# A change to a kernel

A Trainium2 kernel in raw Bass. Each change is traced through the code before it is run; then its result is given, and at the end why.

## The inputs

From the reference program:

~~~python
D_MODEL = 1024
BATCH = 1
SEQ = 512
DEPTH = 2
GLA_HEADS = 4
GLA_DK = 64
GLA_DV = 128
GLA_GATE_RANK = 16
GLA_GATE_TAU = 16.0
GLA_CHUNK = 64
ATT_HEADS = 8
ATT_HD = 64
DILATED_BRANCHES = ((128, 1), (512, 4), (2048, 16))
GLA_QK_W = GLA_HEADS * GLA_DK
GLA_V_W = GLA_HEADS * GLA_DV
ATT_W = ATT_HEADS * ATT_HD
AB_IN_W = 2 * GLA_QK_W + 2 * GLA_V_W + GLA_GATE_RANK + 3 * ATT_W
AB_OUT_W = GLA_V_W + ATT_W
D_RNN = 1024
RNN_BLOCKS = 8
RNN_BLOCK_W = D_RNN // RNN_BLOCKS
CONV_W = 4
LRU_C = 8.0
PEER_HEADS = 8
PEER_NKEYS = 128
PEER_EXPERTS = PEER_NKEYS * PEER_NKEYS
PEER_DQ = 256
PEER_TOPK = 16
PEER_BLOCK = 128
NORM_EPS = 1e-6
N_EVEN = (DEPTH + 1) // 2
N_ODD = DEPTH // 2
kernel_name = "hybrid_gla_dilated_rglru_peer"
_drawn_inputs = setup_inputs
def setup_inputs(seed: int = 0) -> dict:
    key = jax.random.key(seed)
    ks = jax.random.split(key, 24)
    nrm = jax.random.normal
    D = D_MODEL
    lru_u = jax.random.uniform(ks[14], (N_ODD, D_RNN), minval=0.9, maxval=0.999)
    lru_a = lru_u ** (1.0 / LRU_C)
    return {
        "x": nrm(ks[0], (BATCH, SEQ, D), jnp.float32),
        "mix_norm": 1.0 + 0.02 * nrm(ks[1], (DEPTH, D)),
        "ffn_norm": 1.0 + 0.02 * nrm(ks[2], (DEPTH, D)),
        "ab_w_in": nrm(ks[3], (N_EVEN, D, AB_IN_W)) * D ** -0.5,
        "gla_w_alpha": nrm(ks[4], (N_EVEN, GLA_GATE_RANK, GLA_QK_W)) * GLA_GATE_RANK ** -0.5,
        "gla_b_alpha": 0.1 * nrm(ks[5], (N_EVEN, GLA_QK_W)),
        "gla_head_gain": 1.0 + 0.02 * nrm(ks[6], (N_EVEN, GLA_V_W)),
        "ab_w_out": nrm(ks[7], (N_EVEN, AB_OUT_W, D)) * AB_OUT_W ** -0.5,
        "c_w_in": nrm(ks[8], (N_ODD, D, 2 * D_RNN)) * D ** -0.5,
        "c_conv_w": nrm(ks[9], (N_ODD, CONV_W, D_RNN)) * CONV_W ** -0.5,
        "c_conv_b": 0.02 * nrm(ks[10], (N_ODD, D_RNN)),
        "c_w_rgate": nrm(ks[11], (N_ODD, RNN_BLOCKS, RNN_BLOCK_W, RNN_BLOCK_W)) * RNN_BLOCK_W ** -0.5,
        "c_b_rgate": 0.02 * nrm(ks[12], (N_ODD, D_RNN)),
        "c_w_igate": nrm(ks[13], (N_ODD, RNN_BLOCKS, RNN_BLOCK_W, RNN_BLOCK_W)) * RNN_BLOCK_W ** -0.5,
        "c_b_igate": 0.02 * nrm(ks[15], (N_ODD, D_RNN)),
        "c_lambda": jnp.log(lru_a) - jnp.log1p(-lru_a),
        "c_w_out": nrm(ks[16], (N_ODD, D_RNN, D)) * D_RNN ** -0.5,
        "peer_w_query": nrm(ks[17], (DEPTH, D, PEER_HEADS * PEER_DQ)) * D ** -0.5,
        "peer_sub_keys": nrm(ks[18], (DEPTH, PEER_HEADS, 2, PEER_NKEYS, PEER_DQ // 2)) * (PEER_DQ // 2) ** -0.5,
        "peer_u": nrm(ks[19], (DEPTH, PEER_EXPERTS, D)) * D ** -0.5,
        "peer_v": nrm(ks[20], (DEPTH, PEER_EXPERTS, D)) * (PEER_HEADS * PEER_TOPK) ** -0.5,
        "final_norm": 1.0 + 0.02 * nrm(ks[21], (D,)),
    }
def setup_inputs(seed=0):
    import zlib
    import numpy as np
    out = dict(_drawn_inputs(seed))
    spreads = {}
    factors = {'ffn_norm': 6.536,
     'gla_b_alpha': 2.842,
     'gla_head_gain': 5.704,
     'c_b_rgate': 64.0,
     'c_b_igate': 39.407,
     'final_norm': 7.54}
    for name, (base, spread) in spreads.items():
        noise = np.random.default_rng([zlib.crc32(name.encode()), seed]).standard_normal(out[name].shape)
        drawn = base * np.exp(spread * noise) if base else spread * noise
        out[name] = __import__('jax').numpy.asarray(drawn.astype(out[name].dtype))
    for name, factor in factors.items():
        out[name] = (out[name] * factor).astype(out[name].dtype)
    return out
~~~

## The kernel

This version passes the check below. Parts that the changes do not touch are left out, as marked.

~~~python
import math
from contextlib import ExitStack
import numpy as np
import concourse.bass as bass
from concourse import mybir
F32 = mybir.dt.float32
I32 = mybir.dt.int32
U32 = mybir.dt.uint32
ALU = mybir.AluOpType
ACT = mybir.ActivationFunctionType
AX = mybir.AxisListType
P = 128
D = 1024
KD = D // P
T = 512
NT = T // P
EPS = 1e-6
BC = 256
GH, GDK, GDV, GRANK, GCHUNK = 4, 64, 128, 16, 64
GPAIRS = GH * GDK // P
GV_W = GH * GDV
GATE_TAU = 16.0
AH, AHD = 8, 64
BRANCHES = ((128, 1), (512, 4), (2048, 16))
RT = D // P
CONV = 4
LRU_C = 8.0
PH, PK, NKEYS = 8, 16, 128
# ... lines 29 to 39 left out
NCAND = _at
class Scope:
    def __init__(self, nc, name):
        self.nc, self.name, self.stack = nc, name, ExitStack()
# ... lines 44 to 48 left out
    def sb(self, name, shape, dt=F32):
        return self.stack.enter_context(self.nc.sbuf_tensor(f"{self.name}_{name}", shape, dt))
    def at(self, name, place, shape, dt=F32):
# ... lines 52 to 58 left out
ROOM = 48312
BUFS = 9
HALF = T // 2
GROUP = 32
QUADS = P // GROUP
class Room:
    def __init__(self, nc, s, words):
        self.s, self.words, self.next = s, words, 0
        self.base = nc.lookup_mloc(s.sb("room", [P, words])).addr
# ... lines 68 to 70 left out
    def sb(self, name, shape, dt=F32):
        first = self.next
        self.next = first + -(-math.prod(shape[1:]) // 8) * 8
        return self.part(name, first, shape, dt)
class Choice:
    PAIRS = PH // 2
    def __init__(self, nc, s, consts, scores, bank, room):
        self.nc, self.iota, self.scores = nc, consts["iota"], scores
        self.ci = bank[:, 4, 0:PH * NCAND].rearrange("p (h n) -> p h n", h=PH)
        self.at = bank[:, 4, PH * NCAND:PH * NCAND + NCAND]
# ... lines 81 to 111 left out
        for values, copy, best, at in lists:
# ... lines 113 to 117 left out
        for _, copy, best, at in lists:
# ... lines 119 to 131 left out
        for src, dst in ((tv, self.cv), (tf, self.ci)):
# ... lines 133 to 143 left out
    def numbers(self, dve, p, h0):
        nc = self.nc
        at = self.at.unsqueeze(1).to_broadcast([P, PK, NCAND])
# ... lines 147 to 165 left out
    def pair(self, dve, p, g):
        nc, heads, halves = self.nc, slice(2 * g, 2 * g + 2), slice(4 * g, 4 * g + 4)
# ... lines 168 to 171 left out
        for src, dst in ((tv, self.cv), (tf, self.ci)):
# ... lines 173 to 196 left out
class Experts:
    ORDER = [GROUP * j + q for q in range(GROUP) for j in range(QUADS)]
    def __init__(self, nc, s, choice, A, consts, bank, resid, scale, gain_rows, ring, lhs, room):
        self.nc, self.choice, self.ident, self.ps, self.resid, self.scale = nc, choice, consts["ident"], bank, resid, scale
        self.u, self.v, self.gain, self.ring, self.lhs = (A["u0"], A["u1"]), (A["v0"], A["v1"]), gain_rows, ring, lhs
        self.bufs = len(ring)
        self.hid = room.sb("hid", [P, HK])
        self.act_out = room.sb("act_out", [P, HK])
        self.idT = room.sb("id_by_slot", [P, 2, P], I32)
        (self.gain_in, self.cleared, self.x_there, self.dotted, self.gelued, self.weighed, self.turned, self.placed, self.id_turned,
         self.ids, self.v_done, self.added) = (s.sem(f"e_{x}") for x in (
             "gain_in", "cleared", "x_there", "dotted", "gelued", "weighed", "turned", "placed", "id_turned", "ids", "v_done", "added"))
        self.landed = [s.sem(f"landed{k}") for k in range(self.bufs)]
# ... lines 210 to 288 left out
class Weights:
    def __init__(self, nc, s, bufs, bank):
        self.nc, self.bufs, self.ps = nc, bufs, bank
        self.count = len(bufs)
        self.used, self.taken = s.sem("w_used"), s.sem("w_taken")
        self.loaded = [s.sem(f"w_loaded{k}") for k in range(self.count)]
# ... lines 295 to 298 left out
    PIECES = 2 * KD
    def product(self, pe, b, xT, by_row, pieces=range(PIECES)):
        nc = self.nc
        w = self.bufs[b % self.count].rearrange("p (k c) -> p k c", k=KD)
        for n in pieces:
            a, d = divmod(n, KD)
            out, cols = self.ps[:, b % 2, a * HALF:(a + 1) * HALF], slice(a * P, (a + 1) * P)
# ... lines 306 to 317 left out
class Norms:
    def __init__(self, nc, s, resid, gains, ident, bank):
        self.nc, self.resid, self.gains, self.ident, self.ps = nc, resid, gains, ident, bank
        self.ss, self.ms, self.root, self.rs = (s.sb(f"n_{x}", [P, 8, 2]) for x in ("ss", "ms", "root", "rs"))
        self.squared, self.mean, self.rooted, self.scaled, self.normed, self.turned, self.x_there = (
            s.sem(f"n_{x}") for x in ("squared", "mean", "rooted", "scaled", "normed", "turned", "x_there"))
# ... lines 324 to 326 left out
    def scale(self, act, n, rows):
# ... lines 328 to 337 left out
    def gain(self, act, n, xT, d, b):
        act.wait_ge(self.turned, 4 * n + d // 2 + 1)
        self.nc.scalar.activation(xT[:, d], self.ps[:, b, (d % 2) * HALF:(d % 2 + 1) * HALF], ACT.Copy,
                                  scale=self.gains[:, 2 * (n % 2) + n // 4, d:d + 1]).then_inc(self.x_there, 1)
# ... lines 342 to 344 left out
    def mean_dve(self, dve, n):
        dve.wait_ge(self.squared, 2 * n + 2)
        self.nc.vector.tensor_scalar(self.ms[:, n], self.ss[:, n], 1.0 / D, EPS, ALU.mult, ALU.add).then_inc(self.mean, 1)
# ... lines 348 to 350 left out
    def turn(self, pe, n, rows):
        for t in range(2):
            pe.wait_ge(self.normed, n + t + 1)
            for d in range(KD):
                at = (d % 2) * HALF + t * P
                last = self.nc.tensor.transpose(self.ps[:, d // 2, at:at + P], rows[:, t, d * P:(d + 1) * P], self.ident[:])
                if t == 1 and d % 2 == 1:
                    last.then_inc(self.turned, 1)
    def turn_sums(self, pe, n, i):
        if i >= 2:
            pe.wait_ge(self.x_there, KD * n + 2 * (i - 1))
        for d in (2 * i, 2 * i + 1):
            for t in range(2):
                at = (d % 2) * HALF + t * P
                last = self.nc.tensor.transpose(self.ps[:, 2 + i % 2, at:at + P], self.resid[:, 2 * (n // 2 % 2) + t, d * P:(d + 1) * P], self.ident[:])
        last.then_inc(self.turned, 1)
class Tail:
    def __init__(self, nc, s, A, layer, out_blocks, firsts, weights, norms, bank, resid, scores, keys, q, rows, xT, choice):
        self.nc, self.layer, self.firsts, self.w, self.norms, self.ps, self.resid = nc, layer, firsts, weights, norms, bank, resid
        self.out_blocks, self.query_blocks, self.keys_dram = out_blocks, A["w_query"][layer], A["keysT"][layer]
        self.scores, self.keys, self.q, self.rows, self.xT, self.choice = scores, keys, q, rows, xT, choice
        self.keys_in, self.s_done, self.s_taken = (s.sem(f"t{layer}_{x}") for x in ("keys_in", "s_done", "s_taken"))
# ... lines 373 to 381 left out
    def act_norm(self, act, hf):
        for d in range(KD):
            self.norms.gain(act, self.n(hf), self.xT, d, 2 + d // 2 % 2)
        act.wait_ge(self.w.taken, self.firsts[hf] + 4)
# ... lines 386 to 388 left out
    def act_query(self, act, hf, blocks=range(PH)):
        for i in blocks:
# ... lines 391 to 394 left out
            self.nc.scalar.activation(self.q[:, m % 2], self.w.result(b), ACT.Copy).then_inc(self.w.taken, 1)
# ... lines 396 to 399 left out
    def act_scores(self, act, hf, i):
# ... lines 401 to 406 left out
        for t in range(2):
            last = self.nc.scalar.activation(self.scores[:, 2 * hf + t, 2 * i:2 * i + 2].rearrange("p o c -> p (o c)"),
                                             self.ps[:, 2 + m % 2, t * 2 * NKEYS:(t + 1) * 2 * NKEYS], ACT.Copy,
                                             scale=self.norms.rs[:, self.n(hf), t:t + 1])
        last.then_inc(self.s_taken, 1)
    def out_dve(self, dve, hf, i):
# ... lines 413 to 415 left out
        self.nc.vector.tensor_tensor(out, self.w.result(b), out, ALU.add).then_inc(self.w.taken, 1)
# ... lines 417 to 421 left out
    def pe_turn(self, pe, hf, i):
        pe.wait_ge(self.w.taken, self.firsts[hf] + i + 1)
        self.norms.turn_sums(pe, self.n(hf), i)
    def pe_query(self, pe, hf, i):
        if i == 0:
            pe.wait_ge(self.norms.x_there, KD * (self.n(hf) + 1))
# ... lines 428 to 435 left out
    def pe_scores(self, pe, hf, i):
        m = hf * PH + i
        pe.wait_ge(self.w.taken, self.firsts[hf] + 4 + i + 1)
# ... lines 439 to 442 left out
        for t in range(2):
            for o in range(2):
                at = (2 * t + o) * NKEYS
                last = self.nc.tensor.matmul(self.ps[:, 2 + m % 2, at:at + NKEYS], self.q[:, m % 2, o, t * P:(t + 1) * P],
                                             self.keys[:, (2 * i + o) * NKEYS:(2 * i + o + 1) * NKEYS], start=True, stop=True)
        last.then_inc(self.s_done, 1)
# ... lines 449 to 460 stand in the diff
        self.gg = place("gla_gate", 4096, [P, 2, GV_W])
        self.glr = place("gate_rank", 5120, [P, HALF])
        self.aq = place("att_q", 5376, [P, AH // 2, HALF])
        self.ak = place("att_k", 6400, [P, AH // 2, T])
        self.av = place("att_v", 8448, [P, NT, AH * AHD])
# ... lines 466 to 474 left out
        self.rows = own("rows", 0, [P, 2, D])
        self.zt, self.e, self.ln, self.b, self.qd, self.ki, self.ke = (own(f"gla_{x}", 512 * k, [P, M, HALF]) for k, x in enumerate((
            "z", "e", "ln", "b", "qd", "ki", "ke")))
# ... lines 478 to 485 stand in the diff
        names = ("consts ranked glr z_done zb absd ed lnd scand expd ended eke_d ke_there k_turned rows_there dec_there a_done masked kv_done "
                 "states o_done o_taken silu ssd rooted gla_done chain bias0 bias1 qk_done biased neg prob p_turned kept av_done recip av_taken "
# ... lines 488 to 493 left out
        self.bias_in = (self.bias0, self.bias1)
# ... lines 495 to 500 left out
    def sp_constants(self, sp):
        A = self.A
        for dst, src in ((self.scan_mask[:], A["scan_mask"].partition_broadcast(P)), (self.causal[:], A["causal"]), (self.w_alpha[:], A["w_alpha"]),
                         (self.head_gain[:], A["head_gain"].partition_broadcast(P)), (self.w_rank[:], A["w_glr"]), (self.b_alpha[:], A["b_alpha"])):
            sp.dma_start(dst, src).then_inc(self.consts, 16)
# ... lines 506 to 522 stand in the diff
            last = self.nc.tensor.matmul(self.ps[0:GRANK, 4, 0:HALF], self.w_rank[:, d], self.xT[:, d], start=d == 0, stop=d == KD - 1)
        last.then_inc(self.ranked, 1)
    def z_pe(self, pe, g):
        pe.wait_ge(self.glr_there, g + 1)
        if g:
            pe.wait_ge(self.w.taken, self.FIRST[g] + self.IN)
# ... lines 529 to 532 left out
    def gla_scores_pe(self, pe, g, t):
        if t == 0:
            pe.wait_ge(self.dec_there, g + 1)
        else:
            pe.wait_ge(self.masked, 2 * g + t)
        for h in range(GH):
            m, r = h // 2, slice(GDK * (h % 2), GDK * (h % 2) + GDK)
            last = self.nc.tensor.matmul(self.ps[:, self.A_BANK[g][h % 2], m * P:(m + 1) * P], self.ki[g][r, m, t * P:(t + 1) * P],
                                         self.qd[g][r, m, t * P:(t + 1) * P], start=True, stop=True)
        last.then_inc(self.a_done, 1)
    def gla_turn_pe(self, pe, g):
        pe.wait_ge(self.ke_there, g + 1)
        for m in range(GPAIRS):
            for t in range(2):
                at = (m * 2 + t) * P
                last = self.nc.tensor.transpose(self.ps[:, self.T_BANK[g], at:at + P], self.ke[g][:, m, t * P:(t + 1) * P], self.ident[:])
# ... lines 549 to 554 stand in the diff
                m, hh = h // 2, h % 2
                at = m * HALF + t * GDV
                last = self.nc.tensor.matmul(self.ps[GDK * hh:GDK * hh + GDK, self.KV_BANK[g][c % 2], at:at + GDV],
                                             self.keN[g][r, t, m, GDK * hh:GDK * hh + GDK],
                                             self.gv[r, t, h * GDV:(h + 1) * GDV], start=True, stop=True)
        last.then_inc(self.kv_done, 1)
    def gla_out_pe(self, pe, g, t):
# ... lines 562 to 566 left out
        for h in range(GH):
            m, hh = h // 2, h % 2
            r, cols, o = slice(GDK * hh, GDK * hh + GDK), slice(m * GDV, (m + 1) * GDV), self.O_BANK[g][hh]
            last = self.nc.tensor.matmul(self.ps[:, o, cols], self.att[:, t, h], self.gv[:, t, h * GDV:(h + 1) * GDV], start=True, stop=False)
            for c in (2 * t, 2 * t + 1):
                half = GCHUNK * (c % 2)
                last = self.nc.tensor.matmul(self.ps[half:half + GCHUNK, o, cols], self.qd[g][r, m, c * GCHUNK:(c + 1) * GCHUNK],
                                             self.state[r, m, c], start=False, stop=True)
# ... lines 575 to 617 stand in the diff
        pe.wait_ge(self.m_there, 4 * (g + 1))
# ... lines 619 to 628 stand in the diff
        self.nc.scalar.activation(self.glr[0:GRANK], self.ps[0:GRANK, 4, 0:HALF], ACT.Copy).then_inc(self.glr_there, 1)
    def gla_logs_act(self, act, g):
        nc = self.nc
        act.wait_ge(self.zb, g + 1)
        nc.scalar.activation(self.e[g][:], self.zt[g][:], ACT.Abs).then_inc(self.absd, 1)
        act.wait_ge(self.absd, g + 1)
        nc.scalar.activation(self.ln[g][:], self.e[g][:], ACT.Exp, scale=-1.0).then_inc(self.ed, 1)
        act.wait_ge(self.ed, g + 1)
        nc.scalar.activation(self.e[g][:], self.ln[g][:], ACT.Ln, bias=1.0).then_inc(self.lnd, 1)
    def gla_decays_act(self, act, g):
        nc = self.nc
        act.wait_ge(self.scand, GPAIRS * (g + 1))
        nc.scalar.activation(self.e[g][:], self.b[g][:], ACT.Exp, scale=1.0 / GATE_TAU).then_inc(self.expd, 1)
        nc.scalar.activation(self.ln[g][:], self.b[g][:], ACT.Exp, scale=-1.0 / GATE_TAU).then_inc(self.expd, 1)
        act.wait_ge(self.ended, g + 1)
        nc.scalar.activation(self.zt[g][:], self.zt[g][:], ACT.Exp, scale=1.0 / GATE_TAU).then_inc(self.eke_d, 1)
    def gla_rows_act(self, act, g):
# ... lines 646 to 656 stand in the diff
        ins.then_inc(self.o_taken, 1)
    def gla_root_act(self, act, g):
# ... lines 659 to 676 stand in the diff
            self.nc.scalar.activation(self.mixT[g][:, 2 * k:2 * k + 2], self.ps[:, k].rearrange("p (a t) -> p a t", a=2),
                                      ACT.Copy).then_inc(self.m_there, 1)
# ... lines 679 to 698 left out
        end = bc[:, :, GCHUNK - 1:GCHUNK].to_broadcast([P, GPAIRS * 4, GCHUNK])
        nc.vector.tensor_tensor(z[:].rearrange("p m (n c) -> p (m n) c", c=GCHUNK), end, bc, ALU.subtract).then_inc(self.ended, 1)
# ... lines 701 to 706 stand in the diff
        nc.vector.tensor_tensor(self.ke[g][:], self.qk[:, M:2 * M], self.zt[g][:], ALU.mult).then_inc(self.ke_there, 1)
    def gla_mask_dve(self, dve, g, t):
        dve.wait_ge(self.a_done, 2 * g + t + 1)
        lo = self.A_BANK[g][0]
        self.nc.vector.copy_predicated(self.att[:, t].rearrange("p (m a) i -> p a m i", a=2), self.causal[:].rearrange("p (a m i) -> p a m i", a=2, m=GPAIRS),
                                       self.ps[:, lo:lo + 2, 0:GPAIRS * P].rearrange("p a (m i) -> p a m i", i=P)).then_inc(self.masked, 1)
    def gla_states_dve(self, dve, g):
# ... lines 714 to 716 left out
        for c in range(chunks):
            for m in range(GPAIRS):
                at = m * HALF + c // 2 * GDV
# ... lines 720 to 725 left out
    def gla_gate_dve(self, dve, g):
        nc, sg = self.nc, self.sg[g][:]
        dve.wait_ge(self.silu, g + 1)
# ... lines 729 to 735 stand in the diff
        nc.vector.tensor_scalar(self.ss[:], self.ss[:], 1.0 / GDV, EPS, ALU.mult, ALU.add).then_inc(self.ssd, 1)
        self.link(dve, nc.vector.tensor_tensor(o, o, self.sg[g][:], ALU.mult))
# ... lines 738 to 744 stand in the diff
        nc, scale = self.nc, float(AHD) ** -0.5
        if u < 2 * AH:
            h, tl, t, x = self.unit(g, u)
            w = (t + 1) * P
            dve.wait_ge(self.bias_in[h % 2], 16 * (g * AH // 2 + h // 2 + 1))
# ... lines 750 to 768 stand in the diff
    FIRST = (48, 68)
    def __init__(self, nc, s, A, weights, norms, tail, bank, xT, xb, gb, xc, ig, av, rows, wr, wi, experts):
        self.nc, self.A, self.w, self.norms, self.tail, self.ps, self.xT, self.xb, self.gb, self.xc = nc, A, weights, norms, tail, bank, xT, xb, gb, xc
        self.ig, self.av, self.rg, self.rows, self.wr, self.wi, self.experts = ig, av, gb, rows, wr, wi, experts
        self.cw, self.vec, self.sp8 = s.sb("conv_w", [P, RT, CONV]), s.sb("vec", [P, 4, RT]), s.sb("sp8", [P, 8, RT])
        self.hc = s.sb("h_carry", [P, RT])
        self.hx = s.sb("h_first", [P, RT])
        self.mid = bank[:, 2:4].rearrange("p b (a t) -> p (b a) t", a=2)
        (self.loaded, self.chain, self.conved, self.carried, self.g_done, self.gated, self.exps, self.lam_abs, self.lam_exp, self.sp_there,
         self.q_there, self.q_rooted, self.y_there, self.a_squared, self.bent, self.mid_read) = (s.sem(f"rec_{x}") for x in (
             "loaded", "chain", "conved", "carried", "g_done", "gated", "exps", "lam_abs", "lam_exp", "sp_there", "q_there", "q_rooted", "y_there",
             "a_squared", "bent", "mid_read"))
        self.links = 0
# ... lines 782 to 786 left out
    def sp_constants(self, sp):
        A = self.A
        for dst, src in ((self.wr[:], A["w_rgate"]), (self.wi[:], A["w_igate"]), (self.cw[:], A["conv_w"]),
                         (self.vec[:, 0], A["conv_b"]), (self.vec[:, 1], A["b_rgate"]), (self.vec[:, 2], A["b_igate"]),
                         (self.vec[:, 3], A["lam"])):
            sp.dma_start(dst, src).then_inc(self.loaded, 16)
    def sp_in(self, sp, hf, i):
        self.w.load(sp, self.FIRST[hf] + i, self.A["w_c_in"][i])
    def softplus_act(self, act):
# ... lines 796 to 799 left out
        nc.scalar.activation(self.sp8[:, 1], self.sp8[:, 0], ACT.Exp, scale=-1.0).then_inc(self.lam_exp, 1)
    def act_in(self, act, hf):
# ... lines 802 to 809 left out
        for i in range(RT // 2):
# ... lines 811 to 814 left out
            nc.scalar.activation(self.xb[:, 2 * i:2 * i + 2, CONV - 1:], self.w.result(b), ACT.Copy).then_inc(self.w.taken, 1)
    def act_gate_in(self, act, hf):
        for i in range(RT // 2):
            b = self.FIRST[hf] + RT // 2 + i
            act.wait_ge(self.w.used, b + 1)
            self.nc.scalar.activation(self.gb[hf][:, 2 * i:2 * i + 2], self.w.result(b), ACT.Gelu_apprx_tanh).then_inc(self.w.taken, 1)
    def gates_act(self, act, hf):
        nc, rg = self.nc, self.rg[hf]
        for g in range(RT):
            act.wait_ge(self.g_done, hf * RT + g + 1)
            nc.scalar.activation(rg[:, g], self.ps[:, 2 + g % 2, 0:HALF], ACT.Sigmoid, bias=self.vec[:, 1, g:g + 1])
            nc.scalar.activation(self.ig[hf][:, g], self.ps[:, 2 + g % 2, HALF:], ACT.Sigmoid, bias=self.vec[:, 2, g:g + 1]).then_inc(self.gated, 1)
        act.wait_ge(self.sp_there, 1)
        act.wait_ge(self.gated, (hf + 1) * RT)
        for g in range(RT):
            nc.scalar.activation(self.av[:, g], rg[:, g], ACT.Exp, scale=self.sp8[:, 6, g:g + 1]).then_inc(self.exps, 1)
# ... lines 831 to 833 left out
        nc.scalar.activation(self.xb[:, :, CONV - 1:], self.av[:], ACT.Square).then_inc(self.a_squared, 1)
    def decay_act(self, act, hf):
        nc, M = self.nc, RT // 2
        for h in range(2):
# ... lines 838 to 840 left out
            for g in range(M):
                nc.scalar.activation(self.mid[:, g], self.rg[hf][:, M * h + g], ACT.Tanh, scale=self.sp8[:, 7, M * h + g:M * h + g + 1]).then_inc(self.bent, 1)
            act.wait_ge(self.q_there, x + 1)
            nc.scalar.activation(self.mid, self.xb[:, M * h:M * h + M, CONV - 1:], ACT.Sqrt).then_inc(self.q_rooted, 1)
    def conv_dve(self, dve, hf):
        nc, x, cw, M = self.nc, self.xb, self.cw, RT // 2
        last = CONV - 1
        if hf == 0:
            nc.vector.memset(x[:, :, 0:last], 0.0).then_inc(self.carried, 1)
        dve.wait_ge(self.w.taken, self.FIRST[hf] + M)
# ... lines 851 to 866 left out
        if hf == 0:
            dve.wait_ge(self.conved, RT)
            nc.vector.tensor_copy(x[:, :, 0:last], x[:, :, HALF:HALF + last]).then_inc(self.carried, 1)
# ... lines 870 to 891 left out
    def y_dve(self, dve, hf):
        dve.wait_ge(self.w.taken, self.FIRST[hf] + self.IN)
        self.nc.vector.tensor_tensor(self.av[:], self.gb[hf][:], self.ig[hf][:], ALU.mult).then_inc(self.y_there, 1)
# ... lines 895 to 912 left out
    def in_pe(self, pe, hf):
        n = 4 + 2 * hf
        pe.wait_ge(self.w.taken, self.FIRST[hf])
        if hf:
            pe.wait_ge(self.tail.s_taken, hf * PH)
        self.norms.turn(pe, n, self.rows)
        pe.wait_ge(self.norms.x_there, KD * (n + 1))
        for i in range(RT // 2):
            self.w.product(pe, self.FIRST[hf] + i, self.xT, False)
# ... lines 922 to 924 left out
    def gates_pe(self, pe, hf, g):
# ... lines 926 to 930 left out
        elif g == 0:
            pe.wait_ge(self.norms.x_there, KD * (5 + 2 * hf))
        nc.tensor.matmul(self.ps[:, 2 + g % 2, 0:HALF], self.wr[:, g], self.xc[:, g], start=True, stop=True)
        nc.tensor.matmul(self.ps[:, 2 + g % 2, HALF:], self.wi[:, g], self.xc[:, g], start=True, stop=True).then_inc(self.g_done, 1)
class Final:
    def __init__(self, nc, s, resid, out, rows, gain, experts):
        self.nc, self.resid, self.rows, self.gain, self.experts = nc, resid, rows, gain, experts
        self.out = out.rearrange("(t p) d -> p t d", p=P)
        self.ss, self.ms, self.root, self.rs = (s.sb(f"f_{x}", [P, NT]) for x in ("ss", "ms", "root", "rs"))
        self.squared, self.mean, self.rooted, self.scaled, self.there, self.stored = (s.sem(f"f_{x}") for x in (
            "squared", "mean", "rooted", "scaled", "there", "stored"))
# ... lines 942 to 946 left out
    def act(self, act, c):
        act.wait_ge(self.experts.added, NT + c + 1)
        self.nc.scalar.activation(self.rows[:, c], self.resid[:, c], ACT.Square, accum_out=self.ss[:, c:c + 1]).then_inc(self.squared, 1)
        act.wait_ge(self.mean, c + 1)
        self.nc.scalar.activation(self.root[:, c:c + 1], self.ms[:, c:c + 1], ACT.Sqrt).then_inc(self.rooted, 1)
    def dve(self, dve, c):
        nc = self.nc
        dve.wait_ge(self.squared, c + 1)
        nc.vector.tensor_scalar(self.ms[:, c:c + 1], self.ss[:, c:c + 1], 1.0 / D, EPS, ALU.mult, ALU.add).then_inc(self.mean, 1)
# ... lines 956 to 965 left out
def trunk(nc, A, out):
    with Scope(nc, "main") as s:
        resid = s.sb("resid", [P, NT, D])
        gains = s.sb("gains", [P, 4, KD])
        ident = s.sb("ident", [P, P])
        iota = s.sb("iota", [P, P])
        consts = {"ident": ident, "iota": iota}
        bank = s.ps("bank", [P, 8, T])
        room = Room(nc, s, ROOM)
# ... lines 975 to 977 left out
        place = lambda name, at, shape, dt=F32: part(name, 12288 + at, shape, dt)
        own = lambda name, at, shape: [part(f"{name}{k}", 4096 * k + at, shape) for k in range(2)]
        room.next = 12288 + 16520
        wbuf = room.sb("w_block", [P, 2, KD * BC])
        choice = Choice(nc, s, consts, scores, bank, room)
# ... lines 983 to 989 stand in the diff
        xb, xc = place("branch_x", 0, [P, RT, CONV - 1 + HALF]), place("conv", 2080, [P, RT, HALF])
        xT, av = place("xT1", 4128, [P, KD, HALF]), place("a_gate", 6176, [P, RT, HALF])
        wr, wi = place("w_rgate", 8224, [P, RT, P]), place("w_igate", 9248, [P, RT, P])
        rows1 = place("rows1", 2080, [P, 2, D])
        tail1 = Tail(nc, s, A, 1, A["w_c_out"], (56, 76), weights, norms, bank, resid, scores, keys, place("q1", 10272, [P, 2, 2, HALF]),
# ... lines 995 to 1001 stand in the diff
        final = Final(nc, s, resid, out, part("f_rows", 0, [P, NT, D]), gain_rows[2], experts)
        loaded = [s.sem(f"loaded{k}") for k in range(2)]
        block = s.block()
        @block.sync
        def _(sp):
            x = A["x"].rearrange("(t p) d -> p t d", p=P)
            sp.dma_start(resid[:, 0:2], x[:, 0:2]).then_inc(loaded[0], 16)
            sp.dma_start(ident[:], A["ident"]).then_inc(loaded[0], 16)
            sp.dma_start(gains[:], A["gains"]).then_inc(loaded[0], 16)
# ... lines 1011 to 1013 left out
            sp.dma_start(resid[:, 2:4], x[:, 2:4]).then_inc(loaded[1], 16)
            sp.dma_start(iota[:], A["iota"].partition_broadcast(P)).then_inc(loaded[1], 16)
# ... lines 1016 to 1026 stand in the diff
                tail0.sp_query(sp, g)
            sp.wait_ge(tail0.s_done, 2 * PH)
            mix1.sp_constants(sp)
            tail1.sp_keys(sp)
            sp.dma_start(gain_rows[1], A["ffn_rows"][1].partition_broadcast(P)).then_inc(experts.gain_in, 16)
            sp.dma_start(gain_rows[2], A["final_norm"].partition_broadcast(P)).then_inc(experts.gain_in, 16)
# ... lines 1033 to 1043 left out
        def _(act):
            def norm0(g):
                for t in range(2):
                    norms.squares(act, 2 * g, mix0.rows[g], t)
                norms.scale(act, 2 * g, mix0.rows[g])
# ... lines 1049 to 1069 stand in the diff
            norm0(1)
            tail0.act_query(act, 0)
            norms.gains_in(act, 2, mix0.xT)
            for p in range(2 * NT):
# ... lines 1074 to 1094 left out
                experts.put(act, p)
                if p == 0:
# ... lines 1097 to 1102 stand in the diff
                if p == 1:
                    tail0.act_query(act, 1, range(EARLY, PH))
# ... lines 1105 to 1116 left out
        def _(dve):
            mix0.start_dve(dve)
            norms.mean_dve(dve, 0)
            norms.scale_dve(dve, 0)
# ... lines 1121 to 1134 stand in the diff
                norms.mean_dve(dve, n)
                norms.scale_dve(dve, n)
# ... lines 1137 to 1211 left out
        @block.tensor
        def _(pe):
# ... lines 1214 to 1236 stand in the diff
                tail0.pe_out(pe, 0, i, mix0.mixT[0])
                if i:
# ... lines 1239 to 1305 left out
def kernel(**inputs):
# ... lines 1307 to 1309 left out
    def blocks(w, starts, width=BC):
        return np.ascontiguousarray(np.stack([w[:, c:c + width].reshape(KD, P, width).transpose(1, 0, 2).reshape(P, KD * width)
                                              for c in starts]))
    def columns(v):
        return np.ascontiguousarray(v.reshape(-1, P).T)
    qk, vw, aw = GH * GDK, GV_W, AH * AHD
    at_gv, at_gg, at_glr = 2 * qk, 2 * qk + vw, 2 * qk + 2 * vw
    at_aq = at_glr + GRANK
    at_ak, at_av = at_aq + aw, at_aq + 2 * aw
    w_in = x["ab_w_in"][0]
# ... lines 1320 to 1327 left out
    att_bias = (math.sqrt(AHD) * (penalty[:, None, :] - slopes[None, :, None] * delta[:, None, :])).astype(np.float32)
    j, i = np.arange(P)[:, None], np.arange(P)[None, :]
    causal = np.tile(((j <= i) & (j // GCHUNK == i // GCHUNK)).astype(np.int32), (1, GH))
    arrays = {
        "x": x["x"].reshape(T, D),
        "gains": np.stack([columns(x[n][k]) for n in ("mix_norm", "ffn_norm") for k in range(2)], axis=1),
        "ident": np.eye(P, dtype=np.float32),
        "iota": np.arange(P, dtype=np.float32),
        "scan_mask": (np.arange(HALF) % GCHUNK != 0).astype(np.float32),
# ... lines 1337 to 1343 stand in the diff
        "w_out0": blocks(x["ab_w_out"][0], wide),
        "w_c_in": blocks(x["c_w_in"][0], [*range(D, 2 * D, BC), *range(0, D, BC)]),
# ... lines 1346 to 1363 left out
    feed, A = {}, {}
    for name, a in arrays.items():
        feed[f"in_{name}"] = np.ascontiguousarray(a)
        A[name] = nc.dram_tensor(f"in_{name}", a.shape, mybir.dt.from_np(a.dtype), kind="ExternalInput").ap()
# ... lines 1368 to 1371 left out
~~~

## The check

Each version is built for the chip and then run in the instruction-level simulator with its race detector on. The run must end, and the outputs must be finite and agree with the reference within bounds. A version can fail by a data race, a semaphore race, a deadlock, NaN or inf, wrong values, a read of memory that it has not written, or a refusal by the build. The simulator fills memory that was never written with NaN and refuses most reads of bytes that still belong to an earlier tile.

## Change 1, to the kernel above

~~~diff
--- before.py
+++ after.py
@@ -449,12 +449,12 @@
 class First:
     IN = 12
     FIRST = (0, 24)
-    BY_ROW = (2, 3, 4, 5, 10, 11)
+    BY_ROW = (2, 5, 8, 9, 10, 11)
     A_BANK, T_BANK, KV_BANK, O_BANK = ((2, 3), (0, 1)), (4, 2), ((5, 6), (3, 4)), ((4, 7), (2, 3))
-    ATT_O = ((5, 6), (4, 4))
-    def __init__(self, nc, s, A, weights, norms, bank, resid, ident, place, own):
+    BIASES = (0, 0, 0, 2, 3, 4, 6, 7, 8, 8, 8, 8)
+    def __init__(self, nc, s, A, weights, norms, bank, resid, ident, place, own, ring):
         self.nc, self.A, self.w, self.norms, self.ps, self.resid, self.ident = nc, A, weights, norms, bank, resid, ident
-        self.mixed = place("mixed", 0, [P, 2, D])
+        self.mixed = ring[:, 0:2], place("mixed", 0, [P, 2, D])
         self.xT = place("xT0", 0, [P, KD, HALF])
         self.qk = place("gla_qk", 2048, [P, 2 * GPAIRS, HALF])
         self.gv = place("gla_v", 3072, [P, 2, GV_W])
@@ -478,8 +478,7 @@
         self.sg = own("gla_sg", 1024, [P, 2, GV_W])
         self.keN = own("gla_k_rows", 3584, [P, 2, M, P])
         self.sq = own("gla_sq", 2048, [P, 2, GV_W])
-        self.sc, self.pr, self.pT = (own(f"att_{x}", 1024 * k, [P, 2, T]) for k, x in enumerate(("s", "p", "pT")))
-        self.bias = own("att_bias", 3072, [P, 2, T])
+        self.sc, self.pr, self.pT, self.bias = (own(f"att_{x}", 1024 * k, [P, 2, T])[1] for k, x in enumerate(("s", "p", "pT", "bias")))
         self.mixT = own("mixT", 0, [P, KD, HALF])
         self.ss, self.root = s.sb("gla_ss", [P, 2, GH]), s.sb("gla_root", [P, 2, GH])
         self.mx, self.nb, self.den, self.rden = (s.sb(f"att_{x}", [P, 2 * 2 * AH]) for x in ("mx", "nb", "den", "rden"))
@@ -506,17 +505,22 @@
     def sp_in(self, sp, g, i):
         self.w.load(sp, self.FIRST[g] + i, self.A["w_ab"][i])
     def sp_bias(self, sp, g, h):
-        if h == 0:
+        if g and h == 0:
             sp.wait_ge(self.gla_done, g + 1)
         if h >= 2:
             sp.wait_ge(self.biased, g * 2 * AH + 2 * (h - 2) + 2)
-        sp.dma_start(self.bias[g][:, h % 2], self.A["att_bias"][h]).then_inc(self.bias_in[h % 2], 16)
+        sp.dma_start(self.bias[:, h % 2], self.A["att_bias"][h]).then_inc(self.bias_in[h % 2], 16)
     def turn_pe(self, pe, g):
         self.norms.turn(pe, 2 * g, self.rows[g])
     def in_pe(self, pe, g, i):
         if i == 0:
             pe.wait_ge(self.norms.x_there, KD * (2 * g + 1))
         self.w.product(pe, self.FIRST[g] + i, self.xT, i in self.BY_ROW)
+    def in_piece(self, pe, g, x):
+        i, n = divmod(x, self.w.PIECES)
+        if x == 0:
+            pe.wait_ge(self.norms.x_there, KD * (2 * g + 1))
+        self.w.product(pe, self.FIRST[g] + i, self.xT, i in self.BY_ROW, (n,))
     def rank_pe(self, pe, g):
         pe.wait_ge(self.consts, self.CONSTS)
         for d in range(KD):
@@ -549,6 +553,7 @@
         last.then_inc(self.k_turned, 1)
     def gla_kv_pe(self, pe, g):
         pe.wait_ge(self.rows_there, g + 1)
+        pe.wait_ge(self.w.taken, self.FIRST[g] + 10)
         for c in range(4 - g):
             r, t = slice(GCHUNK * (c % 2), GCHUNK * (c % 2) + GCHUNK), c // 2
             for h in range(GH):
@@ -575,43 +580,49 @@
         last.then_inc(self.o_done, 1)
     def unit(self, g, u):
         return u // 2, u % 2, 2 * g + u % 2, g * 2 * AH + u
+    def raw(self, g, x, t):
+        return self.ps[:, x % 2 if g else 5, 0:(t + 1) * P]
+    def turned(self, g, x, t):
+        return self.ps[:, 2 + x % 2 if g else 6, 0:(t + 1) * P]
+    def sums(self, g):
+        return self.ps[:, 4 if g else 7, 0:AHD]
     def att_pe(self, pe, g, u):
         nc, n = self.nc, 2 * AH
-        if u == 0:
+        if u == 0 and g:
             pe.wait_ge(self.gla_done, g + 1)
-            pe.wait_ge(self.w.taken, self.FIRST[g] + self.IN)
+        if u in (0, AH):
+            pe.wait_ge(self.w.taken, self.FIRST[g] + (6 if u else 3))
         if u < n:
             h, tl, t, x = self.unit(g, u)
             r = slice(AHD * (h % 2), AHD * (h % 2) + AHD)
-            if u >= 2:
-                pe.wait_ge(self.biased, x - 1)
-            nc.tensor.matmul(self.ps[:, u % 2, 0:(t + 1) * P], self.aq[r, h // 2, tl * P:(tl + 1) * P],
+            if u >= 1 + g:
+                pe.wait_ge(self.biased, x - g)
+            nc.tensor.matmul(self.raw(g, x, t), self.aq[r, h // 2, tl * P:(tl + 1) * P],
                              self.ak[r, h // 2, 0:(t + 1) * P], start=True, stop=True).then_inc(self.qk_done, 1)
         if 1 <= u <= n:
             h, tl, t, x = self.unit(g, u - 1)
             pe.wait_ge(self.prob, x + 1)
-            if u - 1 >= 2:
-                pe.wait_ge(self.kept, x - 1)
+            if u - 1 >= 1 + g:
+                pe.wait_ge(self.kept, x - g)
             for k in range(t + 1):
-                last = nc.tensor.transpose(self.ps[:, 2 + x % 2, k * P:(k + 1) * P], self.pr[g][:, x % 2, k * P:(k + 1) * P], self.ident[:])
+                last = nc.tensor.transpose(self.turned(g, x, t)[:, k * P:(k + 1) * P], self.pr[:, x % 2, k * P:(k + 1) * P], self.ident[:])
             last.then_inc(self.p_turned, 1)
         if u >= 2:
             h, tl, t, x = self.unit(g, u - 2)
             pe.wait_ge(self.kept, x + 1)
-            if u - 2 >= 2:
-                pe.wait_ge(self.av_taken, x - 1 + g)
-            elif u - 2 == 1 and g:
+            if u > 2:
                 pe.wait_ge(self.av_taken, x)
             for k in range(t + 1):
-                last = nc.tensor.matmul(self.ps[:, self.ATT_O[g][x % 2], 0:AHD], self.pT[g][:, x % 2, k * P:(k + 1) * P],
+                last = nc.tensor.matmul(self.sums(g), self.pT[:, x % 2, k * P:(k + 1) * P],
                                         self.av[:, k, h * AHD:(h + 1) * AHD], start=k == 0, stop=k == t)
             last.then_inc(self.av_done, 1)
     def mix_turn_pe(self, pe, g):
         pe.wait_ge(self.av_taken, (g + 1) * 2 * AH)
+        pe.wait_ge(self.gla_done, g + 1)
         for d in range(KD):
             for t in range(2):
                 at = (d % 2) * HALF + t * P
-                last = self.nc.tensor.transpose(self.ps[:, d // 2, at:at + P], self.mixed[:, t, d * P:(d + 1) * P], self.ident[:])
+                last = self.nc.tensor.transpose(self.ps[:, d // 2, at:at + P], self.mixed[g][:, t, d * P:(d + 1) * P], self.ident[:])
             if d % 2 == 1:
                 last.then_inc(self.m_turned, 1)
     def out_wait_pe(self, pe, g):
@@ -619,10 +630,10 @@
     def in_act(self, act, g, i):
         b = self.FIRST[g] + i
         act.wait_ge(self.w.used, b + 1)
-        cols = slice((i % 2) * HALF, (i % 2 + 1) * HALF)
-        dst = (self.qk[:, 2 * i:2 * i + 2] if i < 2 else self.gv[:, :, cols] if i < 4 else self.gg[:, :, cols] if i < 6 else
-               self.aq[:, 2 * (i - 6):2 * (i - 6) + 2] if i < 8 else self.ak[:, 2 * (i - 8):2 * (i - 8) + 2, g * HALF:(g + 1) * HALF] if i < 10 else
-               self.av[:, 2 * g:2 * g + 2, cols])
+        heads, cols = slice(2 * (i // 3), 2 * (i // 3) + 2), slice((i % 2) * HALF, (i % 2 + 1) * HALF)
+        dst = (self.aq[:, heads] if i in (0, 3) else self.ak[:, heads, g * HALF:(g + 1) * HALF] if i in (1, 4) else
+               self.av[:, 2 * g:2 * g + 2, cols] if i in (2, 5) else self.qk[:, 2 * (i - 6):2 * (i - 6) + 2] if i < 8 else
+               self.gv[:, :, cols] if i < 10 else self.gg[:, :, cols])
         self.nc.scalar.activation(dst, self.w.result(b), ACT.Copy).then_inc(self.w.taken, 1)
     def rank_act(self, act, g):
         act.wait_ge(self.ranked, g + 1)
@@ -646,11 +657,12 @@
         act.wait_ge(self.k_turned, g + 1)
         self.nc.scalar.activation(self.keN[g][:].rearrange("p t m k -> p m t k"),
                                   self.ps[:, self.T_BANK[g]].rearrange("p (m t k) -> p m t k", m=GPAIRS, t=2), ACT.Copy).then_inc(self.rows_there, 1)
+    def gla_silu_act(self, act, g):
         act.wait_ge(self.dec_there, g + 1)
         self.nc.scalar.activation(self.sg[g][:], self.gg[:], ACT.Sigmoid).then_inc(self.silu, 1)
     def gla_out_act(self, act, g, t):
         act.wait_ge(self.o_done, 2 * g + t + 1)
-        o = self.mixed[:, t, 0:GV_W].rearrange("p (m a v) -> p a m v", a=2, v=GDV)
+        o = self.mixed[g][:, t, 0:GV_W].rearrange("p (m a v) -> p a m v", a=2, v=GDV)
         lo = self.O_BANK[g]
         for a in range(2):
             ins = self.nc.scalar.activation(o[:, a], self.ps[:, lo[a], 0:GPAIRS * GDV].rearrange("p (m v) -> p m v", v=GDV), ACT.Copy)
@@ -659,18 +671,25 @@
         act.wait_ge(self.ssd, g + 1)
         self.nc.scalar.activation(self.root[:], self.ss[:], ACT.Sqrt).then_inc(self.rooted, 1)
     def att_act(self, act, g, u):
+        self.att_exp_act(act, g, u)
+        self.att_keep_act(act, g, u)
+    def att_exp_act(self, act, g, u):
         nc = self.nc
         h, tl, t, x = self.unit(g, u)
         w = (t + 1) * P
         act.wait_ge(self.neg, x + 1)
         if u >= 2:
             act.wait_ge(self.p_turned, x - 1)
-        nc.scalar.activation(self.pr[g][:, x % 2, 0:w], self.sc[g][:, x % 2, 0:w], ACT.Exp, bias=self.nb[:, x:x + 1], scale=float(AHD) ** -0.5,
+        nc.scalar.activation(self.pr[:, x % 2, 0:w], self.sc[:, x % 2, 0:w], ACT.Exp, bias=self.nb[:, x:x + 1], scale=float(AHD) ** -0.5,
                              accum_out=self.den[:, x:x + 1]).then_inc(self.prob, 1)
+    def att_keep_act(self, act, g, u):
+        nc = self.nc
+        h, tl, t, x = self.unit(g, u)
+        w = (t + 1) * P
         act.wait_ge(self.p_turned, x + 1)
         if u >= 2:
             act.wait_ge(self.av_done, x - 1)
-        nc.scalar.activation(self.pT[g][:, x % 2, 0:w], self.ps[:, 2 + x % 2, 0:w], ACT.Copy).then_inc(self.kept, 1)
+        nc.scalar.activation(self.pT[:, x % 2, 0:w], self.turned(g, x, t), ACT.Copy).then_inc(self.kept, 1)
     def mix_turn_act(self, act, g):
         for k in range(4):
             act.wait_ge(self.m_turned, 4 * g + k + 1)
@@ -701,6 +720,7 @@
     def gla_keys_dve(self, dve, g):
         nc, M = self.nc, GPAIRS
         dve.wait_ge(self.expd, 2 * (g + 1))
+        dve.wait_ge(self.w.taken, self.FIRST[g] + 8)
         nc.vector.scalar_tensor_tensor(self.qd[g][:], self.qk[:, 0:M], float(GDK) ** -0.5, self.e[g][:], ALU.mult, ALU.mult)
         nc.vector.tensor_tensor(self.ki[g][:], self.qk[:, M:2 * M], self.ln[g][:], ALU.mult).then_inc(self.dec_there, 1)
         dve.wait_ge(self.eke_d, g + 1)
@@ -729,7 +749,7 @@
         self.link(dve, nc.vector.tensor_tensor(sg, sg, self.gg[:], ALU.mult))
         self.link(dve, nc.vector.tensor_tensor(sg, sg, self.head_gain[:].unsqueeze(1).to_broadcast([P, 2, GV_W]), ALU.mult))
     def gla_out_dve(self, dve, g):
-        nc, o = self.nc, self.mixed[:, :, 0:GV_W]
+        nc, o = self.nc, self.mixed[g][:, :, 0:GV_W]
         dve.wait_ge(self.o_taken, 2 * g + 2)
         self.link(dve, nc.vector.tensor_tensor(self.sq[g][:], o, o, ALU.mult))
         self.link(dve, nc.vector.tensor_reduce(self.ss[:], self.sq[g][:].rearrange("p t (h v) -> p t h v", v=GDV), AX.X, ALU.add))
@@ -738,7 +758,7 @@
         dve.wait_ge(self.rooted, g + 1)
         self.link(dve, nc.vector.reciprocal(self.root[:], self.root[:]))
         for t in range(2):
-            of = self.mixed[:, t, 0:GV_W].rearrange("p (h v) -> p h v", v=GDV)
+            of = self.mixed[g][:, t, 0:GV_W].rearrange("p (h v) -> p h v", v=GDV)
             last = nc.vector.tensor_tensor(of, of, self.root[:, t].unsqueeze(2).to_broadcast([P, GH, GDV]), ALU.mult)
         last.then_inc(self.gla_done, 1)
     def att_dve(self, dve, g, u):
@@ -750,19 +770,20 @@
             dve.wait_ge(self.qk_done, x + 1)
             if u >= 2:
                 dve.wait_ge(self.prob, x - 1)
-            nc.vector.tensor_tensor_reduce(out=self.sc[g][:, x % 2, 0:w], in0=self.ps[:, x % 2, 0:w], in1=self.bias[g][:, h % 2, T - w:T],
+            nc.vector.tensor_tensor_reduce(out=self.sc[:, x % 2, 0:w], in0=self.raw(g, x, t), in1=self.bias[:, h % 2, T - w:T],
                                            scale=1.0, scalar=NEG, op0=ALU.add, op1=ALU.max,
                                            accum_out=self.mx[:, x:x + 1]).then_inc(self.biased, 1)
             dve.wait_ge(self.biased, x + 1)
             nc.vector.tensor_scalar(self.nb[:, x:x + 1], self.mx[:, x:x + 1], -scale, None, ALU.mult).then_inc(self.neg, 1)
-        if u >= 3:
-            h, tl, t, x = self.unit(g, u - 3)
+        late = 2 + g
+        if u >= late:
+            h, tl, t, x = self.unit(g, u - late)
             dve.wait_ge(self.prob, x + 1)
             nc.vector.reciprocal(self.rden[:, x:x + 1], self.den[:, x:x + 1]).then_inc(self.recip, 1)
             dve.wait_ge(self.recip, x + 1)
             dve.wait_ge(self.av_done, x + 1)
-            nc.vector.tensor_scalar(self.mixed[:, tl, GV_W + h * AHD:GV_W + (h + 1) * AHD],
-                                    self.ps[:, self.ATT_O[g][x % 2], 0:AHD],
+            nc.vector.tensor_scalar(self.mixed[g][:, tl, GV_W + h * AHD:GV_W + (h + 1) * AHD],
+                                    self.sums(g),
                                     self.rden[:, x:x + 1], None, ALU.mult).then_inc(self.av_taken, 1)
 class Recurrent:
     IN = 2 * RT // 2
@@ -983,7 +1004,8 @@
         gain0 = room.sb("gain0", [P, D])
         weights = Weights(nc, s, [wbuf[:, k] for k in range(2)], bank)
         norms = Norms(nc, s, resid, gains, ident, bank)
-        mix0 = First(nc, s, A, weights, norms, bank, resid, ident, place, own)
+        ring = room.sb("ring", [P, BUFS, D])
+        mix0 = First(nc, s, A, weights, norms, bank, resid, ident, place, own, ring)
         keys = place("keys", 12800, [P, 2 * PH * NKEYS])
         tail0 = Tail(nc, s, A, 0, A["w_out0"], (12, 36), weights, norms, bank, resid, scores, keys, place("q0", 4096, [P, 2, 2, HALF]),
                      place("rows0", 0, [P, 2, D]), place("xT_query0", 2048, [P, KD, HALF]), choice)
@@ -995,7 +1017,6 @@
                      rows1, xT, choice)
         gain_rows = [gain0[:], place("gain1", 11296, [P, D])[:], place("gain2", 14848, [P, D])[:]]
         scale = lambda p: norms.rs[:, p // 2 * 2 + 1, p % 2:p % 2 + 1]
-        ring = room.sb("ring", [P, BUFS, D])
         experts = Experts(nc, s, choice, A, consts, bank, resid, scale, gain_rows, [ring[:, k] for k in range(BUFS)], lhs, room)
         mix1 = Recurrent(nc, s, A, weights, norms, tail1, bank, xT, xb, own("gate_x", 0, [P, RT, HALF]), xc, own("i_gate", 2048, [P, RT, HALF]),
                          av, rows1, wr, wi, experts)
@@ -1016,11 +1037,15 @@
             tail0.sp_keys(sp)
             sp.dma_start(gain_rows[0], A["ffn_rows"][0].partition_broadcast(P)).then_inc(experts.gain_in, 16)
             for g in range(2):
+                heads = 0
                 for i in range(2 - 2 * g, mix0.IN):
                     mix0.sp_in(sp, g, i)
+                    while g == 0 and heads < mix0.BIASES[i]:
+                        mix0.sp_bias(sp, g, heads)
+                        heads += 1
                 for i in range(2):
                     tail0.sp_out(sp, g, i)
-                for h in range(AH):
+                for h in range(heads, AH):
                     mix0.sp_bias(sp, g, h)
                 for i in range(2, 4):
                     tail0.sp_out(sp, g, i)
@@ -1049,21 +1074,25 @@
             act.wait_ge(loaded[0], 48)
             norm0(0)
             norms.gains_in(act, 0, mix0.xT)
-            for i in range(6):
-                mix0.in_act(act, 0, i)
-            mix0.rank_act(act, 0)
-            mix0.gla_logs_act(act, 0)
-            for i in range(6, 9):
-                mix0.in_act(act, 0, i)
-            mix0.gla_decays_act(act, 0)
-            for i in range(9, mix0.IN):
-                mix0.in_act(act, 0, i)
-            mix0.gla_rows_act(act, 0)
+            for n in range(mix0.IN * weights.PIECES):
+                if n % weights.PIECES == weights.PIECES - 1:
+                    mix0.in_act(act, 0, n // weights.PIECES)
+                if n == 33:
+                    mix0.rank_act(act, 0)
+                if n == 41:
+                    mix0.gla_logs_act(act, 0)
+                if n == 52:
+                    mix0.gla_decays_act(act, 0)
+                if n == 143:
+                    mix0.gla_rows_act(act, 0)
+                if n % 6 == 5 and 0 <= n // 6 - 8 < 2 * AH:
+                    mix0.att_exp_act(act, 0, n // 6 - 8)
+                if n % 6 == 3 and 0 <= n // 6 - 9 < 2 * AH:
+                    mix0.att_keep_act(act, 0, n // 6 - 9)
+            mix0.gla_silu_act(act, 0)
             for t in range(2):
                 mix0.gla_out_act(act, 0, t)
             mix0.gla_root_act(act, 0)
-            for u in range(2 * AH):
-                mix0.att_act(act, 0, u)
             mix0.mix_turn_act(act, 0)
             tail0.act_norm(act, 0)
             act.wait_ge(loaded[1], 32)
@@ -1097,6 +1126,7 @@
                     mix0.gla_logs_act(act, 1)
                     mix0.gla_decays_act(act, 1)
                     mix0.gla_rows_act(act, 1)
+                    mix0.gla_silu_act(act, 1)
                     for t in range(2):
                         mix0.gla_out_act(act, 1, t)
                     mix0.gla_root_act(act, 1)
@@ -1121,14 +1151,15 @@
             dve.wait_ge(mix0.consts, mix0.CONSTS)
             mix0.gla_z_dve(dve, 0)
             mix0.gla_scan_dve(dve, 0)
-            mix0.gla_keys_dve(dve, 0)
-            mix0.gla_mask_dve(dve, 0, 0)
+            for u in range(2 * AH + 2):
+                mix0.att_dve(dve, 0, u)
+                if u == 13:
+                    mix0.gla_keys_dve(dve, 0)
+                if u in (15, 16):
+                    mix0.gla_mask_dve(dve, 0, u - 15)
             mix0.gla_states_dve(dve, 0)
-            mix0.gla_mask_dve(dve, 0, 1)
             mix0.gla_gate_dve(dve, 0)
             mix0.gla_out_dve(dve, 0)
-            for u in range(2 * AH + 3):
-                mix0.att_dve(dve, 0, u)
             for i in range(4):
                 tail0.out_dve(dve, 0, i)
             for n in (1, 2):
@@ -1214,23 +1245,23 @@
             tails = {1: (tail0, 1), 3: (tail1, 0), 5: (tail1, 1)}
             pe.wait_ge(loaded[0], 48)
             mix0.turn_pe(pe, 0)
-            for i in range(6):
-                mix0.in_pe(pe, 0, i)
-            mix0.rank_pe(pe, 0)
-            for i in range(6, 8):
-                mix0.in_pe(pe, 0, i)
-                if i == 6:
+            for n in range(mix0.IN * weights.PIECES):
+                mix0.in_piece(pe, 0, n)
+                if n == 31:
+                    mix0.rank_pe(pe, 0)
+                if n == 36:
                     mix0.z_pe(pe, 0)
-            for i in range(8, mix0.IN):
-                mix0.in_pe(pe, 0, i)
-            mix0.gla_scores_pe(pe, 0, 0)
-            mix0.gla_turn_pe(pe, 0)
-            mix0.gla_kv_pe(pe, 0)
-            mix0.gla_scores_pe(pe, 0, 1)
+                if n % 6 == 2 and 0 <= n // 6 - 8 < 2 * AH + 2:
+                    mix0.att_pe(pe, 0, n // 6 - 8)
+                if n == 140:
+                    mix0.gla_scores_pe(pe, 0, 0)
+                    mix0.gla_turn_pe(pe, 0)
+                if n == 148:
+                    mix0.gla_scores_pe(pe, 0, 1)
+                if n == 163:
+                    mix0.gla_kv_pe(pe, 0)
             for t in range(2):
                 mix0.gla_out_pe(pe, 0, t)
-            for u in range(2 * AH + 2):
-                mix0.att_pe(pe, 0, u)
             mix0.mix_turn_pe(pe, 0)
             mix0.out_wait_pe(pe, 0)
             for i in range(4):
@@ -1337,7 +1368,7 @@
         "causal": causal,
         "att_bias": att_bias.transpose(1, 0, 2),
         "w_glr": w_in[:, at_glr:at_glr + GRANK].reshape(KD, P, GRANK).transpose(1, 0, 2),
-        "w_ab": blocks(w_in, [0, qk, at_gv, at_gv + BC, at_gg, at_gg + BC, at_aq, at_aq + BC, at_ak, at_ak + BC, at_av, at_av + BC]),
+        "w_ab": blocks(w_in, [at_aq, at_ak, at_av, at_aq + BC, at_ak + BC, at_av + BC, 0, qk, at_gv, at_gv + BC, at_gg, at_gg + BC]),
         "w_alpha": x["gla_w_alpha"][0],
         "b_alpha": columns(x["gla_b_alpha"][0]),
         "head_gain": x["gla_head_gain"][0],
~~~

### Trace

1. The diff, in order:
- `First` constants: new `BY_ROW`, `BIASES`; `ATT_O` removed; `mixed` becomes a pair, `ring[:, 0:2]` for g=0 and the old place for g=1.
- `sc, pr, pT, bias` become the single k=1 copies (room words 4096 to 8191).
- `sp_bias`: `gla_done` wait only for g=1. New `in_piece`.
- `gla_kv_pe` gains a wait on `w.taken`.
- `att_pe`, `raw`, `turned`, `sums`: g=0 uses PSUM banks 5, 6, 7, one each; waits on `biased`, `kept`, `av_taken`, `w.taken` change.
- `mix_turn_pe` gains a `gla_done` wait; `in_act` and `w_ab` reorder the blocks.
- `gla_silu_act` is split from `gla_rows_act`; `att_act` is split in two.
- `gla_keys_dve` gains a `w.taken` wait; `att_dve` uses lag 2 for g=0.
- `ring` is allocated earlier; the four engine programs interleave attention with the input products for g=0.

2. Block order. `w_ab` is now aq, ak, av, aq', ak', av', q, k, gv, gv', gg, gg'. In `in_act`, i=0 and 3 give aq pairs 0:2 and 2:4, i=1 and 4 the same for ak, i=2 and 5 av columns 0:256 and 256:512. i=6 and 7 give qk, 8 and 9 gv, 10 and 11 gg. `BY_ROW` holds the av, gv and gg blocks. All agree.

3. Ring address. Between the old and new `ring` lines the printed code makes only `place`, `own` and `s.sb` allocations, so `room.next` is unchanged. Expert gathers into the ring need ids derived from the tail, which follows `mix_turn_pe(pe, 0)`. No overlap in time arises.

4. The k=1 attention buffers. `rows[1]` covers 4096 to 6143, over `sc` and `pr`. `norm0(1)` is issued on the scalar queue after `mix_turn_act(act, 0)`, which waits on `m_turned`, and PE first waited `av_taken` ≥ 16. Every g=0 attention access is finished by then. For g=1, `bias` overlaps `ke[1]` and `keN[1]`, and `if g and h == 0` keeps the `gla_done` wait. Closed.

5. Does the SP queue stall on `biased`? `att_pe(u)` runs at n = 50 + 6u. Head 2 is sent after block 4 and needs `biased` ≥ 2, from units 0 and 1 at n=50 and 56; block 5 is first used at n=80. Heads 4 and 5 precede block 7 (n=112) and need units up to 7, at n=92. Head 7 precedes block 9 (n=144) and needs unit 11, at n=116. Head 4 is first used by unit 8 at n=98, and its load sits behind block 6, which needs block 4 used (n=79). No cycle.

6. Steady loop, middle trip u=8. PE waits `w.taken` ≥ 6; `in_act(5)` is at n=95 and `att_pe(8)` at n=98. The qk matmul waits `biased` ≥ 8, so DVE has read bank 5 for unit 7. The transpose waits `prob` ≥ 8 and `kept` ≥ 7, so bank 6 is free. The sum for unit 6 waits `kept` ≥ 7 and `av_taken` ≥ 6, so bank 7 is free. DVE trip 8 handles unit 6 and needs `av_done` ≥ 7, which that trip of PE gives. The scalar queue goes exp 7 (n=95), keep 7 (n=99), exp 8 (n=101); keep 7 needs `p_turned` ≥ 8 from this trip. It advances.

7. First trip: could bank 5 still hold z, whose bank is in left-out lines? `att_pe(0)` waits `w.taken` ≥ 3. On the scalar queue `in_act(2)` (n=47) follows `gla_logs_act` (n=41), which waits `zb` ≥ 1, so DVE has read z. Closed whichever bank it is.

8. The end of the loop. `gla_keys_dve` after u=13 needs `w.taken` ≥ 8: `in_act(7)` at n=127 follows exp 12 (n=125) and keep 11 (n=123), both independent of the keys. At n=140 PE runs `att_pe(15)`, then scores and turn, needing `dec_there` and `ke_there`. At n=148 scores 1 wait `masked` ≥ 1, after DVE trip 15. Trip 17 is at n=152 and needs `kept` ≥ 16 from keep 15 (n=147). `gla_kv_pe` at n=163 needs `w.taken` ≥ 10, from `in_act(9)` at n=159. Its banks 5 and 6 were drained before `kept` 16. No deadlock.

9. g=1. `raw` uses banks 0 and 1, and the wait for all twelve blocks is gone. `z_pe(pe, 1)` still waits `FIRST[g] + IN`, and `gla_done` follows from z. With x−g the waits equal the former x−1 ones; lag is 3 as before. Closed.

10. The moved sigmoid. `gla_silu_act` reads all of `gg`: `activation(self.sg[g][:], self.gg[:], ACT.Sigmoid)`. For g=0 who writes `gg`, and what orders the write before this read? `in_act(10)` at n=175 writes columns 0:256 and `in_act(11)` at n=191 writes 256:512, on the scalar engine. Between n=191 and the sigmoid the scalar queue holds nothing else: exp 15 was at n=143, keep 15 at n=147, and no other branch fires at n=191. `mix0.gla_silu_act(act, 0)` is the next call.

11. Its only wait is `act.wait_ge(self.dec_there, g + 1)`. That increment comes from `gla_keys_dve`, which waited `w.taken` ≥ 8, so it covers blocks 0 to 7 only. `in_act(11)` waits `w.used` ≥ 12. The final increment of that count is PE's, and PE cannot have waited for the completion of `in_act(11)`, which starts only afterwards. No scalar wait covers `w.taken` ≥ 12 before the sigmoid.

12. Is same-engine order enough? The Trainium skill, on VectorE, reports that consecutive same-engine instructions without a semaphore can read stale data, with the same measured for a ScalarE accumulator output used as the next `scale`, and says the vendor's compiler treats a same-engine read-after-write as needing a semaphore. Queue order is issue order. The kernel follows this: `gla_logs_act` waits on `absd` and `ed`, its own increments, between dependent activations, and `gates_act` waits on `gated`.

13. Did the old code have this gap? There `gg` was blocks 4 and 5, and the sigmoid followed a wait on `k_turned`, far after products that reused those result banks. The reorder put `gg` last and removed that distance. For g=1, `gla_logs_act` waits `zb`, which rests on `z_pe` waiting for all twelve blocks, so only g=0 is exposed.

14. Remaining places. `gla_gate_dve` reads `gg` after `silu`, which follows the sigmoid. `mix_turn_pe` rewrites banks 0 to 3 after `gla_done`, behind `silu` and `masked`. `gla_out_pe` needs states, which DVE makes after attention; its exact waits are left out.

15. Weighing. The schedules and bank reuse close. The unordered pair is the write of `gg` by `in_act(11)` and the read by the g=0 sigmoid, adjacent on one queue with no wait on `w.taken`. It exists on every schedule, and a race detector that requires semaphores for same-engine dependencies reports it before any output is compared. The forecast is a data race on SBUF.

Verdict before the run: it fails with a data race (chance of passing: 8 in 100).

### Result

The version failed with a data race.

~~~text
RaceCondition: Single-core race (core 0)
READ(main_gla_gate_73) without proper synchronization with prior op WRITE(main_gla_gate_73) which is Activation instruction #64, but this READ is only synchronized with Activation instructions through #63.
Prior Instruction I-8759 : ACT Activation wait:S[main_w_used]>=11 out=[dt.float32@main_gla_gate_73_set:[[1024, 128], [512, 2], [1, 256]]] in=[dt.float32@main_bank_set:[[4096, 128], [1, 512]], 0, 1, 0] func=ActivationFunctionType.Copy  update:S[main_w_taken]++1
Current Instruction I-8763 : ACT Activation wait:S[main_m_dec_there]>=1 out=[dt.float32@main_gla_sg0_102_set:[[1024, 128], [1, 1024]]] in=[dt.float32@main_gla_gate_73_set:[[1024, 128], [1, 1024]], 0, 1, 0] func=ActivationFunctionType.Sigmoid  update:S[main_m_silu]++1
~~~

## Trying a fix

Steps 10 to 12 found this: the write of main_gla_gate_73 waiting main_w_used>=11 is block 10, Activation #64; the Sigmoid, waiting main_m_dec_there>=1, is synchronized only through #63. It needs self.w.taken >= FIRST[g] + IN, which also covers block 11.

~~~diff
--- before.py
+++ after.py
@@ -659,4 +659,5 @@
                                   self.ps[:, self.T_BANK[g]].rearrange("p (m t k) -> p m t k", m=GPAIRS, t=2), ACT.Copy).then_inc(self.rows_there, 1)
     def gla_silu_act(self, act, g):
+        act.wait_ge(self.w.taken, self.FIRST[g] + self.IN)
         act.wait_ge(self.dec_there, g + 1)
         self.nc.scalar.activation(self.sg[g][:], self.gg[:], ACT.Sigmoid).then_inc(self.silu, 1)
~~~

For g=0 the wait is for 12, reached once blocks 10 and 11 are copied; PE finishes both without waiting for silu, so no cycle forms. For g=1 it asks 36, already met behind z_pe. Later increments follow gla_done, hence the wait. For g=0 the same wait also stands between the last reads of banks 0 and 1 and `mix_turn_pe`, which were already ordered behind `silu`. The risk left is a second fault in the interleaving, or in left-out waits and placements. Chance of passing: 85 in 100.

The patched version passed the check.

The run confirms that the wait for 12 cures the fault without deadlock; the patched version was not run on a chip. The sigmoid gives up only its chance to issue before blocks 10 and 11 are stored, and the new schedule stays. For g=1 the wait adds no order, since `z_pe` already waits for all twelve blocks. `gla_gate_dve` also reads `gg`, but behind `silu`, so it needs no mend.

## Why change 1 failed

The rule comes from the message: on ScalarE a read needs a wait or an explicit drain even after a write on its own engine. Before the change, later products and the `k_turned` wait stood between.

On a chip (not run) harm is unclear. The skill measured stale same-engine reads on VectorE and for a ScalarE accumulator used as `scale`, but also that one intervening VectorE op removes them. Here block 11's copy lies between the named pair.

The trace in hindsight. Steps 10 to 13 decided it, and they hold. Step 15 is incomplete where it says "The unordered pair is the write of `gg` by `in_act(11)`": two writes are unordered, and the reported one is `in_act(10)`.

Steps 5 and 13 leaned on left-out lines of the weight load and product for buffer and bank reuse, and step 14 names its own gap in `gla_out_pe`. The patched version, which differs by one wait, settles for the simulator the doubts of steps 3 to 9 and 14 on ring, overlays, banks and deadlock.

To carry over. When a reorder of products moves a buffer's writes to the end and splits its reader off, check that some chain of waits, the reader's own or earlier ones, orders the last of those writes before the read, even on the same engine.
